# A change to a kernel

A Trainium2 kernel in raw Bass. Each change is traced through the code before it is run; then its result is given, and at the end why.

## The inputs

From the reference program:

~~~python
D_MODEL = 1024
BATCH = 1
SEQ = 128
DEPTH = 2
DEC_BATCH = 1
DEC_SEQ = 256
PAST_LEN = 128
GRID_W = 64
Q_BLOCK = 128
RET_CHUNK = 128
ROPE_BASE = 10000.0
EPS = 1e-6
MLA_HEADS = 8
MLA_NOPE = 64
MLA_ROPE = 32
MLA_V = 64
MLA_Q_LORA = 384
MLA_KV_LORA = 256
GQA_HEADS = 8
GQA_KV_HEADS = 2
GQA_HD = 64
RET_HEADS = 4
RET_DK = 64
RET_DV = 128
DIFF_HEADS = 4
DIFF_D = 64
DIFF_DV = 128
N_BRANCH = 4
BRANCH_W = 512
N_EXPERTS = 32
TOP_K = 4
N_GROUPS = 4
TOPK_GROUPS = 2
EXPERT_FF = 256
SHARED_FF = 256
ROUTE_SCALE = 2.5
IN_COLS = (MLA_Q_LORA + MLA_KV_LORA + MLA_ROPE
           + (GQA_HEADS + 2 * GQA_KV_HEADS) * GQA_HD
           + RET_HEADS * (2 * RET_DK + 2 * RET_DV)
           + DIFF_HEADS * (4 * DIFF_D + DIFF_DV)
           + N_BRANCH * D_MODEL)
kernel_name = "hybrid_diffusion_prefix_trunk_step"
~~~

The reference program's inputs, by name, type and shape:

~~~text
x_prompt: float32 [1, 128, 1024]
x_sample: float32 [1, 256, 1024]
cache_mla_ckv: float32 [1, 2, 128, 256]
cache_mla_kpe: float32 [1, 2, 128, 32]
cache_gqa_k: float32 [1, 2, 128, 2, 64]
cache_gqa_v: float32 [1, 2, 128, 2, 64]
cache_diff_k: float32 [1, 2, 128, 4, 2, 64]
cache_diff_v: float32 [1, 2, 128, 4, 128]
state_ret: float32 [1, 2, 2, 4, 64, 128]
c: float32 [1, 1024]
c_ctx: float32 [1024]
w_mod: float32 [2, 1024, 6144]
b_mod: float32 [2, 6144]
g_pre1: float32 [2, 1024]
g_post1: float32 [2, 1024]
g_pre2: float32 [2, 1024]
g_post2: float32 [2, 1024]
w_in: float32 [2, 1024, 8608]
g_mla_q: float32 [2, 384]
w_mla_uq: float32 [2, 384, 768]
g_mla_kv: float32 [2, 256]
w_mla_ukv: float32 [2, 256, 1024]
g_gqa_q: float32 [2, 64]
g_gqa_k: float32 [2, 64]
ret_decay: float32 [2, 2, 4]
g_ret: float32 [2, 512]
diff_lambda: float32 [2, 4, 64]
g_diff: float32 [2, 128]
w_br: float32 [2, 4, 512, 1024]
w_out: float32 [2, 1024, 1024]
w_router: float32 [2, 1024, 32]
b_router: float32 [2, 32]
w_exp_gu: float32 [2, 32, 1024, 512]
w_exp_down: float32 [2, 32, 256, 1024]
w_sh_gu: float32 [2, 1024, 512]
w_sh_down: float32 [2, 256, 1024]
~~~

## The kernel

This version passes the check below. Parts that the changes do not touch are left out, as marked.

~~~python
import math
from contextlib import ExitStack
import numpy as np
import concourse.bass as bass
from concourse import mybir
P = 128
D = 1024
KD = D // P
T = 3
DEPTH = 2
F32 = mybir.dt.float32
U32 = mybir.dt.uint32
# ... lines 13 to 17 left out
C = 512
Q_LORA, KV_LORA, M_ROPE, M_NOPE, M_V, M_HEADS = 384, 256, 32, 64, 64, 8
M_HD = M_NOPE + M_ROPE
HALF = M_HEADS // 2
HD, G_HEADS, G_KV = 64, 8, 2
R_HEADS, R_DK, R_DV = 4, 64, 128
F_HEADS, F_DV = 4, 128
NE, TOPK, NG, TOPG, FF = 32, 4, 4, 2, 256
# ... lines 26 to 29 left out
SEG = {}
# ... lines 31 to 36 left out
ZC = _at
SEGS = list(SEG)
Z_CQ, Z_CKV, Z_KPE = 0, Q_LORA, Q_LORA + KV_LORA
Z_GQ, Z_GK = SEG["gq"][0], SEG["gkv"][0]
# ... lines 41 to 54 left out
K_ID, K_DF, K_DB, K_MF, K_MB, K_C64 = 0, 128, 256, 384, 512, 640
# ... lines 56 to 89 left out
        self.number, self.taker, self.rank, self.banks, self.before = {}, {}, {}, {}, {}
        self.taken = {"act": 0, "dve": 0}
        self.last = {}
    def add(self, key, taker, bank=None):
        assert key not in self.number
        self.number[key] = len(self.number)
        self.taker[key] = taker
        self.taken[taker] += 1
        self.rank[key] = self.taken[taker]
        self.banks[key] = self.number[key] % 8 if bank is None else bank
        self.before[key] = self.last.get(self.banks[key])
        self.last[self.banks[key]] = key
    def filled(self, key):
        return self.number[key] + 1
    def bank(self, key):
        return self.banks[key]
# ... lines 106 to 111 left out
def plan_jobs():
    jobs = PsumJobs()
# ... lines 114 to 187 left out
            jobs.add(("out", c, t), "act")
    for k in range(KD):
        jobs.add(("h2", k), "act")
    for t in range(T):
# ... lines 192 to 203 stand in the diff
    for i in range(2):
        for h in range(2):
            jobs.add(("xt", i, h), ("act", "dve")[h], BANK_XT + h)
    jobs.add(("gu", 0), "dve", BANK_GU)
# ... lines 208 to 211 left out
NT = NE + MORE + 1
BANK_XT, BANK_GU, BANK_AT, BANK_Y = 0, 2, 4, 5
STEP = (("xt0", "act"), ("xt1", "dve"), ("gu", "dve"), ("aT", "act"), ("y0", "act"), ("y1", "dve"))
TURN_JOBS, TURN_TAKEN = 2 * len(STEP), 6
JOBS = plan_jobs()
SLOTS = 3
SLOT = KD * C
RAW, HIGHS = 4, 2
PIECE = 4 * C
SPLITS = [("z", s, h) for s in SEGS for h in range(2)]
# ... lines 222 to 225 left out
SPLITS, PIECES = SPLITS + _gates + _out, PIECES + _gates + _out
OUT_PIECES = len(SPLITS) - len(_out)
PIECE_AT = {key: i for i, key in enumerate(PIECES)}
# ... lines 229 to 237 left out
def trunk(nc, a):
    J = JOBS
    with ExitStack() as ctx:
        def sb(name, n, parts=P):
            return ctx.enter_context(nc.sbuf_tensor(name, [parts, n], F32))
        def sb_twice(name, n):
            at = -(-nc.sbuf_base // 32) * 32
# ... lines 245 to 248 left out
        zf = sb("zf", 13824)
# ... lines 250 to 269 left out
        vm = sb("vm", 4 * M_HEADS * M_V)
# ... lines 271 to 284 left out
        psum = ctx.enter_context(nc.psum_tensor("psum", [P, 8, C], F32))
# ... lines 286 to 298 left out
        S = dict(zip(names + landed_names, sems))
# ... lines 300 to 305 left out
        def cview(at, n):
            return const[:, at:at + n]
        ident = cview(K_ID, P)
        xv = x[:, :].rearrange("p (t n) -> p t n", t=T)
        hTv = hT[:, :].rearrange("p (k n) -> p k n", k=KD)
# ... lines 311 to 319 left out
        qTv = qT[:, :].rearrange("p (s b n) -> p s b n", s=2, b=4)
        kTv = kT[:, :].rearrange("p (s b n) -> p s b n", s=2, b=4)
# ... lines 322 to 327 left out
        kfb = km[:, :].rearrange("p (t h f d) -> p t h f d", t=T, h=R_HEADS, f=2)
# ... lines 329 to 344 left out
        gtmp = kTv[:, 1, 3]
# ... lines 346 to 348 left out
        m_row = z[:, :, Z_M:Z_M + D]
        acc = zf[:, 0:3 * D].rearrange("p (t n) -> p t n", t=T)
        xn2 = zf[:, 3 * D:6 * D].rearrange("p (t n) -> p t n", t=T)
# ... lines 352 to 357 stand in the diff
        xg = zf[:, 7680:9728].rearrange("p (s n) -> p s n", s=2)
        xT = zf[:, 9728:11776].rearrange("p (s k n) -> p s k n", s=2, k=KD)
        yrow = zf[:, 11776:13824].rearrange("p (s n) -> p s n", s=2)
        ybuf = zf[:, 7680:13824].rearrange("p (s n) -> p s n", s=6)
        slot_f, weight, slot_u = vm[:, 1024:1036], vm[:, 1036:1048], vm[:, 1048:1060].bitcast(U32)
        token_f, token_u = vm[:, 1060:1063], vm[:, 1063:1066].bitcast(U32)
        tokens = vm[:, 1068:1068 + NT].bitcast(U32)
        index = vm[:, 1120:1122].bitcast(U32)
# ... lines 366 to 371 stand in the diff
        rt = Pb[:, :].rearrange("p (s t e) -> p s t e", s=12, t=T)
        R_EXP, R_SC, R_SEL, R_RANK, R_COMB, R_MSEL, R_TOP, R_GRP, R_POS, R_SLOT, R_TMP, R_ROW = range(12)
        def mod_weights(m):
            at = m % SLOTS * SLOT
            return W[:, at:at + SLOT].rearrange("p (k n) -> p k n", k=KD)
        def piece_size(key):
            return {"uq": (3, HALF * M_HD), "ukv": (2, C)}.get(key[0], (4, SEG[key[1]][1] if key[0] == "z" else C))
        def piece(key, tensor=W):
            k, n = piece_size(key)
            at = PIECE_AT[key] % RAW * PIECE
            return tensor[:, at:at + k * n].rearrange("p (k n) -> p k n", k=k)
        def high(j, tensor=Wr):
            k, n = piece_size(SPLITS[j])
            at = (RAW + j % HIGHS) * PIECE
# ... lines 386 to 390 left out
        def expert_gu(s):
            return W[:, s * SLOT:(s + 1) * SLOT].rearrange("p (k n) -> p k n", k=KD)
        def expert_dn(s):
            return W[:, 2 * SLOT + s * SLOT // 2:2 * SLOT + (s + 1) * SLOT // 2].rearrange("p (k n) -> p k n", k=2)
# ... lines 395 to 398 left out
        def filled(key):
            return S["psum_filled"], J.filled(key)
        def emptied(key):
            return S["act_emptied" if J.taker[key] == "act" else "dve_emptied"], J.rank[key]
        def bank(key, n=C, parts=slice(0, P)):
            return psum[parts, J.bank(key), 0:n]
# ... lines 405 to 412 left out
        def in_turn(turn, e, name):
            order = [(i, n) for i in range(2) for n, _ in STEP]
            at = order.index((e, name))
# ... lines 416 to 432 left out
            def link(ins):
                n[0] += 1
                ins.then_inc(sem, 1)
                eng.wait_ge(sem, n[0])
# ... lines 437 to 452 left out
        def keys_of(t):
            return (0,) if t == 0 else (1, 2, 3)
        def queries(g, h, t):
            if g in ("ma", "mb"):
                return qTv[0:M_HD, 0 if g == "ma" else 1, h, t * P:(t + 1) * P]
            return qTv[64 * (h % 2):64 * (h % 2) + 64, 0, h // 2, t * P:(t + 1) * P]
        def keys(g, h, t):
            cols = slice(0, P) if t == 0 else slice(P, 4 * P)
            if g in ("ma", "mb"):
                return kTv[0:M_HD, 0 if g == "ma" else 1, h, cols]
            return kTv[64 * (h % 2):64 * (h % 2) + 64, 0, h // (G_HEADS // G_KV), cols]
# ... lines 464 to 476 left out
        with nc.Block() as block:
# ... lines 478 to 486 left out
            def _(act):
                act.wait_ge(silc_in, 32)
                nc.scalar.activation(silT[:, :], silT[:, :], ACT.Silu).then_inc(silc_ready, 1)
                act.wait_ge(silc_ready, 1)
                act.wait_ge(zeros_ready, 1)
                act.dma_start(a["y_slots"].rearrange("(p i) n -> p i n", i=NT)[:, NE:, :],
                              vm[:, None, 0:D].to_broadcast([P, NT - NE, D])).then_inc(zeros_out, 16)
            @block.vector
            def _(dve):
                nc.vector.memset(vm[:, 0:D], 0.0).then_inc(zeros_ready, 1)
        with nc.Fori(0, DEPTH) as l:
            with nc.Block() as block:
                @block.sync
                def _(sp):
                    for m in range(12):
                        if m >= SLOTS:
                            sp.wait_ge(*filled(("mod", m - SLOTS)))
                        sp.dma_start(mod_weights(m), rows(a["w_mod"], l)[:, m * C:(m + 1) * C].rearrange("(k p) n -> p k n", p=P)
                                     ).then_inc(landed(("mod", m))[0], 16)
                    def source(key):
# ... lines 507 to 510 left out
                        half = slice(key[-1] * 4 * P, (key[-1] + 1) * 4 * P)
                        if kind == "z":
                            at, n = SEG[key[1]]
                            return rows(a["w_in"], l)[half, at:at + n]
                        if kind == "gl":
                            at = ZC + key[1] * D + c * C
# ... lines 517 to 520 left out
                    for i, key in enumerate(PIECES):
                        sp.wait_ge(*(piece_used(PIECES[i - RAW]) if i >= RAW else filled(("mod", 9 + i // 2))))
                        sp.dma_start(piece(key), source(key).rearrange("(k p) n -> p k n", p=P)).then_inc(landed(key)[0], 16)
                    def load_gate_up(s, src):
                        sp.dma_start(expert_gu(s), src.rearrange("(k p) n -> p k n", p=P)).then_inc(S[f"gu_landed{s}"], 16)
# ... lines 526 to 543 left out
                    def write_rows(turn, e, less=(0, 0)):
# ... lines 545 to 548 left out
                        dst = a["y_slots"].rearrange("(p i) n -> p i n", i=NT)[:, bass.ds(turn * 2 + e, 1), :].rearrange("p o n -> p (o n)")
# ... lines 550 to 568 left out
                def _(pool):
# ... lines 570 to 596 left out
                    for kt in range(4):
                        src = tile_rows(c_gk, Z_GK, G_KV * HD, kt).rearrange("p (k d) -> p k d", d=HD)
# ... lines 599 to 675 left out
                def _(act):
# ... lines 677 to 690 left out
                    for buf, name in ((c_ckv, "cache_mla_ckv"), (c_kpe, "cache_mla_kpe"), (c_gk, "cache_gqa_k"),
                                      (c_gv, "cache_gqa_v"), (c_dk, "cache_diff_k"), (c_dv, "cache_diff_v")):
                        src = a[name][0][bass.ds(l, 1)]
                        src = src.rearrange({3: "o s n -> (o s) n", 4: "o s k d -> (o s) (k d)",
                                             5: "o s h c d -> (o s) (h c d)"}[len(a[name].shape) - 1])
                        dma(buf[:, :], src)
                    for r in range(2):
                        src = a["state_ret"][0][bass.ds(l, 1)].rearrange("o r h k v -> (o r) k h v")[r]
# ... lines 699 to 741 left out
                    def empty_z(s, t):
                        at, n = SEG[s]
# ... lines 744 to 746 left out
                    for j in range(Z_PIECES):
                        _, s, half = SPLITS[j]
# ... lines 749 to 757 left out
                    def softmax_maps(g):
                        m = MAPS[g]
                        for i in range(len(m) + 3):
                            if i < len(m):
# ... lines 762 to 768 left out
                                nc.scalar.activation(Pb[:, (i % 3) * 384:(i % 3) * 384 + n], bank(("S",) + key, n), ACT.Exp,
                                                     bias=nmax[:, i % 4:i % 4 + 1], scale=1.0,
                                                     accum_out=rsum[:, i % 4:i % 4 + 1]).then_inc(S["act_emptied"], 1)
                            if 2 <= i < len(m) + 2 and J.taker[("PT",) + m[i - 2]] == "act":
                                empty_turned(i - 2, m)
                    def empty_turned(i, m):
# ... lines 775 to 779 left out
                        nc.scalar.activation(PTb[:, (i % 2) * 384:(i % 2) * 384 + n], bank(key, n),
                                             ACT.Copy).then_inc(S["act_emptied"], 1)
                    for c, g in enumerate(("ma", "mb")):
                        for t in range(T):
# ... lines 784 to 786 left out
                            nc.scalar.activation(qmv[:, t], bank(("qm", c, t), 384).rearrange("p (h d) -> p h d", h=HALF),
                                                 ACT.Copy).then_inc(S["act_emptied"], 1)
                        for h in range(HALF):
# ... lines 790 to 792 left out
                            nc.scalar.activation(qTv[0:M_HD, c, h, :], bank(("mqT", c, h), 384, slice(0, M_HD)), ACT.Copy,
                                                 scale=M_HD ** -0.5).then_inc(S["act_emptied"], 1)
                        softmax_maps(g)
                    for b in range(4):
                        act.wait_ge(*filled(("gqT", b)))
                        nc.scalar.activation(qTv[:, 0, b, :], bank(("gqT", b), 384), ACT.Copy,
                                             scale=HD ** -0.5).then_inc(S["act_emptied"], 1)
# ... lines 800 to 805 left out
                    for b in range(4):
                        act.wait_ge(*filled(("dqT", b)))
                        nc.scalar.activation(qTv[:, 1, b, :], bank(("dqT", b), 384), ACT.Copy,
                                             scale=HD ** -0.5).then_inc(S["act_emptied"], 1)
                    m = MAPS["d"]
                    for i in range(len(m) + 2):
                        if i < len(m):
                            n = P * len(keys_of(m[i][2]))
                            for w in range(2):
# ... lines 815 to 821 left out
                                nc.scalar.activation(Pb[:, s * 384:s * 384 + n], bank((("S1", "S2")[w],) + m[i], n), ACT.Exp,
                                                     bias=nmax[:, r:r + 1], scale=1.0,
                                                     accum_out=rsum[:, r:r + 1]).then_inc(S["act_emptied"], 1)
                        if 1 <= i < len(m) + 1:
                            empty_turned(i - 1, m)
                        if i >= 2:
# ... lines 828 to 831 left out
                            if i >= 4:
                                act.wait_ge(S["act_emptied"], J.rank[("O",) + m[i - 4]])
                            nc.scalar.activation(c_ckv[:, (i % 2) * F_DV:(i % 2 + 1) * F_DV], bank(("O",) + key, F_DV), ACT.Square,
                                                 accum_out=stat[:, 12 + t * 4 + h:13 + t * 4 + h]).then_inc(S["act_emptied"], 1)
                    for j in range(Z_PIECES, Z_PIECES + HIGHS):
                        split_high(j)
                    for b in range(2):
                        act.wait_ge(*filled(("rqT", b)))
                        nc.scalar.activation(qTv[:, 0, b, :], bank(("rqT", b), 384), ACT.Copy).then_inc(S["act_emptied"], 1)
                    for b in range(2):
                        act.wait_ge(*filled(("rkT", b)))
                        nc.scalar.activation(qTv[:, 0, 2 + b, :], bank(("rkT", b), 384), ACT.Copy).then_inc(S["act_emptied"], 1)
                    for h in range(R_HEADS):
                        act.wait_ge(*filled(("qfbT", h)))
                        nc.scalar.activation(qfbT[:, h, :], bank(("qfbT", h), 384), ACT.Copy).then_inc(S["act_emptied"], 1)
                    for t in range(T):
                        act.wait_ge(*filled(("R", t)))
# ... lines 849 to 852 left out
                        ins.then_inc(S["act_emptied"], 1)
# ... lines 854 to 861 left out
                    def gate(n, c, t):
# ... lines 863 to 866 left out
                        nc.scalar.activation(gs[i % 4], bank(("gl", n, c, t)), ACT.Sigmoid).then_inc(S["act_emptied"], 1)
                    for j in range(Z_PIECES, OUT_PIECES):
                        kind, n, c, half = SPLITS[j]
                        if (kind, c, half) == ("gl", 0, 0):
                            for k in range(4):
                                act.wait_ge(*filled(("oT", n, k)))
                                nc.scalar.activation(oT_split[0][:, k], bank(("oT", n, k), 384), ACT.Copy).then_inc(S["oT_high"], 1)
# ... lines 874 to 879 left out
                    for k in range(KD):
                        act.wait_ge(*filled(("mgT", k)))
                        nc.scalar.activation(merged_split[0][:, k], bank(("mgT", k), 384), ACT.Copy).then_inc(S["mgT_high"], 1)
                    def empty_out(c, t):
                        act.wait_ge(*filled(("out", c, t)))
                        nc.scalar.activation(m_row[:, t, c * C:(c + 1) * C], bank(("out", c, t)), ACT.Copy).then_inc(S["act_emptied"], 1)
                    for j in range(OUT_PIECES, len(SPLITS)):
                        _, c, half = SPLITS[j]
# ... lines 888 to 901 left out
                    for t in range(T):
                        act.wait_ge(*filled(("hrow", t, 1)))
                        nc.scalar.activation(xn2[:, t, C:], bank(("hrow", t, 1)), ACT.Copy).then_inc(S["act_emptied"], 1)
                    act.wait_ge(*filled(("route",)))
                    nc.scalar.activation(rt[:, R_EXP], bank(("route",), T * NE).rearrange("p (t e) -> p t e", t=T), ACT.Exp,
                                         scale=-1.0).then_inc(S["act_emptied"], 1)
                    act.dma_start(a["slot_tokens"].rearrange("(p i) o -> p (i o)", i=NT), a["no_tokens"]).then_inc(S["table_reset"], 16)
                    for t in range(T):
# ... lines 910 to 923 stand in the diff
                    act.wait_ge(*filled(("gu", 0)))
                    nc.scalar.activation(silu[:, 0, :], psum[:, BANK_GU, 0:FF], ACT.Silu).then_inc(S["silu_ready"], 1)
                    turns = turns_of(act)
                    def steps(turn, last=False):
                        for e in range(2):
                            less = LESS["filled"][e] if last else 0
                            if not last:
                                act.wait_ge(*job_filled(turn, e, "xt0"))
                                nc.scalar.activation(xT[:, e, 0:4].rearrange("p k n -> p (k n)"), psum[:, BANK_XT, :],
                                                     ACT.Copy).then_inc(S["act_emptied"], 1)
                            if not (last and e == 1):
                                act.wait_ge(*job_filled(turn, e, "gu", 2 if last else 0))
                                nc.scalar.activation(silu[:, 1 - e, :], psum[:, BANK_GU + 1 - e, 0:FF], ACT.Silu).then_inc(S["silu_ready"], 1)
                            act.wait_ge(*job_filled(turn, e, "aT", less))
                            nc.scalar.activation(aT[:, e].rearrange("p f n -> p (f n)"), psum[:, BANK_AT, 0:FF],
                                                 ACT.Copy).then_inc(S["act_emptied"], 1)
                            act.wait_ge(*job_filled(turn, e, "y0", less))
                            act.wait_ge(S[f"y_written{e}"], turn * 16 + 16)
                            nc.scalar.activation(yrow[:, e, 0:C], psum[:, BANK_Y, :], ACT.Copy).then_inc(S["act_emptied"], 1)
# ... lines 943 to 949 left out
                def _(dve):
# ... lines 951 to 959 left out
                    def empty(key, dst, src):
                        dve.wait_ge(*filled(key))
                        V.tensor_copy(dst, src).then_inc(S["dve_emptied"], 1)
# ... lines 963 to 989 left out
                    for m in range(12):
                        dve.wait_ge(*filled(("mod", m)))
                        cols = modrow[:, m * C:(m + 1) * C]
                        V.tensor_tensor(cols, cols, bank(("mod", m), C, slice(0, 2)), ALU.add).then_inc(S["dve_emptied"], 1)
# ... lines 994 to 1033 left out
                    def norm_low_rank(c):
                        at, n, g, done = ((Z_CQ, Q_LORA, "q", "cq_ready"), (Z_CKV, KV_LORA, "kv", "ckv_ready"))[c]
# ... lines 1036 to 1063 left out
                    for kt in range(4):
                        src = c_kpe[:, :] if kt == 1 else z[:, (0, None, 1, 2)[kt], Z_KPE:Z_KPE + M_ROPE]
# ... lines 1066 to 1098 left out
                            V.tensor_copy(vmv[:, kt, c * HALF:(c + 1) * HALF, :], both[:, :, M_NOPE:]).then_inc(S["dve_emptied"], 1)
# ... lines 1100 to 1114 left out
                    for dst, at, q in ((qfb, Z_RQ, 0), (kfb, Z_RK, 2)):
                        src = z[:, :, at:at + R_HEADS * R_DK].rearrange("p t (h d) -> p t h d", h=R_HEADS)
# ... lines 1117 to 1149 left out
                    dve.wait_ge(*filled(("KV", 1)))
                    V.tensor_tensor(state2[0:64], state1[0:64], psum[0:64, J.bank(("KV", 1)), :].rearrange("p (h v) -> p h v", h=R_HEADS),
                                    ALU.add).then_inc(S["dve_emptied"], 1)
                    dve.wait_ge(*filled(("KV", 2)))
                    V.tensor_tensor(state1[64:128], state1[64:128], psum[64:128, J.bank(("KV", 2)), :].rearrange("p (h v) -> p h v", h=R_HEADS),
                                    ALU.add).then_inc(S["dve_emptied"], 1)
                    dve.wait_ge(*emptied(("KV", 2)))
                    V.tensor_copy(state1[0:64], state0v[0:64]).then_inc(S["state_ready"], 1)
                    for t in range(T):
                        for odd in range(2):
                            key = ("A", t, odd)
                            dve.wait_ge(*filled(key))
                            V.tensor_tensor(AT[t][:, odd::2], bank(key, 2 * P).rearrange("p (h n) -> p h n", h=2), mask[:, odd::2],
                                            ALU.mult).then_inc(S["dve_emptied"], 1)
                    split_activations(h_split_gates, 2)
                    dve.wait_ge(*emptied(("R", T - 1)))
# ... lines 1166 to 1170 left out
                    def merge(n, c, t):
                        i = GATES.index((n, c, t))
                        dst = merged[:, t, c * C:(c + 1) * C]
                        dve.wait_ge(*emptied(("gl", n, c, t)))
                        dve.wait_ge(*filled(("br", n, c, t)))
                        V.tensor_tensor(dst if n == 0 else gtmp, bank(("br", n, c, t)), gs[i % 4],
                                        ALU.mult).then_inc(S["dve_emptied"], 1)
# ... lines 1178 to 1180 left out
                    for j in range(Z_PIECES, OUT_PIECES):
                        kind, n, c, half = SPLITS[j]
                        if (kind, c, half) == ("gl", 0, 0):
                            for k in range(4):
                                dve.wait_ge(S["oT_high"], 4 * n + k + 1)
                                V.tensor_tensor(oT_split[1][:, k], bank(("oT", n, k), 384), oT_split[0][:, k].bitcast(F32),
                                                ALU.subtract).then_inc(S["dve_emptied"], 1)
# ... lines 1188 to 1194 left out
                    for k in range(KD):
                        dve.wait_ge(S["mgT_high"], k + 1)
                        V.tensor_tensor(merged_split[1][:, k], bank(("mgT", k), 384), merged_split[0][:, k].bitcast(F32),
                                        ALU.subtract).then_inc(S["dve_emptied"], 1)
# ... lines 1199 to 1220 left out
                    dve.wait_ge(*emptied(("route",)))
# ... lines 1222 to 1257 left out
                    chosen = rt[:, R_TOP]
                    V.tensor_scalar(chosen, rt[:, R_RANK], float(TOPK), None, ALU.is_lt).then_inc(S["chosen_ready"], 1)
                    dve.wait_ge(S["chosen_ready"], 1)
                    link(V.tensor_tensor(rt[:, R_COMB], rt[:, R_SC], chosen, ALU.mult))
                    link(V.tensor_reduce(mu[:, 0:3], rt[:, R_COMB], AX, ALU.add))
                    link(V.reciprocal(mu[:, 0:3], mu[:, 0:3]))
                    link(V.scalar_tensor_tensor(rt[:, R_COMB], rt[:, R_COMB], ROUTE_SCALE,
                                                mu[:, 0:3, None].to_broadcast([P, T, NE]), ALU.mult, ALU.mult))
# ... lines 1266 to 1286 stand in the diff
                    link(V.tensor_scalar(q1, pos, float(P), None, ALU.is_ge))
                    link(V.tensor_scalar(q2, pos, float(2 * P), None, ALU.is_ge))
                    link(V.scalar_tensor_tensor(slot, pos, float(NT), iota[:, None, :].to_broadcast([P, T, NE]), ALU.mult, ALU.add))
                    link(V.scalar_tensor_tensor(rt[:, R_SEL, 0], row_base, float(NE - P * NT), iota, ALU.add, ALU.subtract))
                    link(V.tensor_tensor(tmp, q1, rt[:, R_SEL, 0:1].to_broadcast([P, T, NE]), ALU.mult))
# ... lines 1292 to 1298 left out
                    for src, dst in ((slot, slot_f), (rt[:, R_COMB], weight)):
                        link(V.tensor_tensor(val, hot, src[:, :, None, :].to_broadcast([P, T, TOPK, NE]), ALU.mult))
                        link(V.tensor_reduce(dst.rearrange("p (t k) -> p t k", t=T), val, AX, ALU.add))
                    for t in range(T):
                        ins = V.tensor_scalar(token_f[:, t:t + 1], const[:, K_POS + 3:K_POS + 4], float(t * P), None, ALU.add)
# ... lines 1304 to 1309 stand in the diff
                    j = iota[:, 0:MORE + 1, None].to_broadcast(shape)
                    link(V.tensor_tensor(within, row_base[:, None, :].to_broadcast(shape), j, ALU.is_le))
                    link(V.tensor_tensor(below, row_end[:, None, :].to_broadcast(shape), j, ALU.is_gt))
                    link(V.tensor_tensor(within, within, below, ALU.mult))
                    link(V.tensor_tensor(within, within, iota[:, None, :].to_broadcast(shape), ALU.mult))
                    link(V.tensor_copy(expert_f[:, 0:NE], iota))
                    link(V.tensor_reduce(expert_f[:, NE:NT], within, AX, ALU.add))
                    link(V.tensor_scalar(tmp[:, 0, 0:6], iota[:, 0:12:2], row_end[:, NE - 1:NE], None, ALU.is_lt))
                    link(V.tensor_reduce(turns_f, tmp[:, 0, 0:6], AX, ALU.add))
# ... lines 1319 to 1326 stand in the diff
                    product(BANK_GU, 0, T + 1)
                    turns = turns_of(dve)
                    def steps(turn, last=False):
                        for e in range(2):
                            less = LESS["filled"][e] if last else 0
                            if not last:
                                dve.wait_ge(*job_filled(turn, e, "xt1"))
                                V.tensor_copy(xT[:, e, 4:8].rearrange("p k n -> p (k n)"), psum[:, BANK_XT + 1, :]).then_inc(S["dve_emptied"], 1)
# ... lines 1335 to 1338 left out
                            V.tensor_copy(yrow[:, e, C:], psum[:, BANK_Y + 1, :]).then_inc(S["dve_emptied"], 1)
# ... lines 1340 to 1342 left out
                    for i in range(T * TOPK):
                        dve.wait_ge(S[f"y_landed{i % 6}"], 16 * (i // 6 + 1))
                        V.scalar_tensor_tensor(acc[:, i // TOPK], ybuf[:, i % 6], weight[:, i:i + 1], acc[:, i // TOPK], ALU.mult,
                                               ALU.add).then_inc(S["summed"], 1)
                        dve.wait_ge(S["summed"], i + 1)
                    residual(acc, 1, 5)
                @block.tensor
                def _(pe):
# ... lines 1351 to 1357 stand in the diff
                    def turn_rows(key, sources, n=P):
                        bank_free(key)
                        for i, src in enumerate(sources):
                            ins = nc.tensor.transpose(psum[0:n, J.bank(key), i * P:(i + 1) * P], src, ident)
# ... lines 1362 to 1374 stand in the diff
                        for k in range(KD):
                            col = (q * KD + k) * 2
                            ins = nc.tensor.transpose(psum[:, J.bank(("modT",)), col:col + 2], modrow[:, at + k * P:at + (k + 1) * P],
                                                      const[0:2, K_ID:K_ID + 2])
                    ins.then_inc(S["psum_filled"], 1)
# ... lines 1380 to 1382 left out
                    pe.wait_ge(*emptied(("h1", KD - 1)))
                    def project_split(j, src, k0):
# ... lines 1385 to 1389 left out
                        for t in range(T):
# ... lines 1391 to 1397 left out
                            if last:
                                ins.then_inc(S["psum_filled"], 1)
# ... lines 1400 to 1411 left out
                    def softmax_maps(g):
                        m = MAPS[g]
                        for i in range(len(m) + 3):
# ... lines 1415 to 1421 stand in the diff
                                base = (j % 3) * 384
                                turn_rows(("PT",) + m[j], [Pb[:, base + b * P:base + (b + 1) * P] for b in range(len(keys_of(m[j][2])))])
                            if i >= 3:
                                weigh_values(m[i - 3], (i - 3) % 2)
                    def weigh_values(mp, s):
                        key = ("O",) + mp
# ... lines 1428 to 1434 stand in the diff
                        if c == 0:
                            pe.wait_ge(*emptied(("cqT", 2)))
                        pe.wait_ge(*landed(("uq", c)))
# ... lines 1438 to 1471 left out
                    for i in range(len(m) + 2):
                        if i < len(m):
                            _, h, t = m[i]
                            cols = slice(0, P) if t == 0 else slice(P, 4 * P)
                            for s in range(2):
# ... lines 1477 to 1483 stand in the diff
                            pe.wait_ge(S["pd_ready"], j + 1)
                            base = (j % 2) * 384
                            turn_rows(("PT",) + m[j], [Pb[:, base + b * P:base + (b + 1) * P] for b in range(len(keys_of(m[j][2])))])
# ... lines 1487 to 1495 left out
                    def retained(t, h):
                        return z[:, t, Z_RV + h * R_DV:Z_RV + (h + 1) * R_DV]
                    def part(key, h):
                        return psum[:, J.bank(key), h * P:(h + 1) * P]
# ... lines 1500 to 1506 stand in the diff
                        for odd in range(2):
                            key = ("A", t, odd)
# ... lines 1509 to 1515 stand in the diff
                    for t in range(T):
                        bank_free(("R", t))
                        pe.wait_ge(*emptied(("A", t, 1)))
                        for h in range(R_HEADS):
# ... lines 1520 to 1526 stand in the diff
                            pe.wait_ge(S["head_normed"], n - 1)
                        for k in range(4):
                            turn_rows(("oT", n, k), [z[:, t, OUT_COLS[n] + k * P:OUT_COLS[n] + (k + 1) * P] for t in range(T)])
                        pe.wait_ge(S["h_split"], 2)
                        for c in range(2):
                            for half in range(2):
# ... lines 1533 to 1538 left out
                    pe.wait_ge(*emptied(("mgT", KD - 1)))
# ... lines 1540 to 1542 left out
                    for k in range(KD):
                        turn_rows(("h2", k), [xn2[:, t, k * P:(k + 1) * P] for t in range(T)])
                    pe.wait_ge(*emptied(("h2", KD - 1)))
                    for t in range(T):
                        for c in range(2):
# ... lines 1548 to 1598 stand in the diff
                        for h in range(2):
                            bank_free(("xt", i, h))
                        turn_gathered(i)
                    pe.wait_ge(*emptied(("xt", 0, 0)))
# ... lines 1603 to 1606 left out
                    pe.wait_ge(S["act_emptied"], J.taken["act"])
                    pe.wait_ge(S["dve_emptied"], J.taken["dve"])
                    turns = turns_of(pe)
                    def steps(turn, last=False):
                        for e in range(2):
# ... lines 1612 to 1619 left out
                            if not (last and e == 1):
                                if last:
                                    pe.wait_ge(*job_emptied(*before, "xt0"))
                                    pe.wait_ge(*job_emptied(*before, "xt1"))
                                pe.wait_ge(S[f"gu_landed{1 - e}"], turn * 16 + 32)
# ... lines 1625 to 1637 stand in the diff
            nc.gpsimd.dma_reset(range(sems[0].num, sems[-1].num + 1))
            nc.gpsimd.sem_clear(range(sems[0].num, sems[-1].num + 1))
            nc.all_engine_barrier()
        with nc.Block() as block:
# ... lines 1642 to 1654 left out
def kernel(**inputs):
# ... lines 1656 to 1661 left out
    arrays.update(consts=consts, earlier=earlier, lam_init=lam_init, no_tokens=no_tokens)
# ... lines 1663 to 1665 left out
    a["y_slots"] = nc.dram_tensor("y_slots", (P * NT, D), F32, kind="Internal").ap()
# ... lines 1667 to 1671 left out
~~~

## The check

Each version is built for the chip and then run in the instruction-level simulator with its race detector on. The run must end, and the outputs must be finite and agree with the reference within bounds. A version can fail by a data race, a semaphore race, a deadlock, NaN or inf, wrong values, a read of memory that it has not written, or a refusal by the build. The simulator fills memory that was never written with NaN and refuses most reads of bytes that still belong to an earlier tile.

## Change 1, to the kernel above

~~~diff
--- before.py
+++ after.py
@@ -192,12 +192,10 @@
         for c in range(2):
             jobs.add(("hrow", t, c), "act" if c else "dve")
     jobs.add(("route",), "act")
-    jobs.add(("gu", "s", 0), "dve")
     for t in range(T):
-        if t == T - 1:
-            jobs.add(("place",), "dve")
-        if t + 1 < T:
-            jobs.add(("gu", "s", t + 1), "dve")
+        jobs.add(("gu", "s", t), "dve")
+    jobs.add(("place",), "act")
+    for t in range(T):
         jobs.add(("aT", "s", t), "act")
         jobs.add(("y", "s", t, 0), "dve")
         jobs.add(("y", "s", t, 1), "dve")
@@ -352,6 +350,8 @@
         av = zf[:, 6144:6656].rearrange("p (s n) -> p s n", s=2)
         silu = zf[:, 6656:7168].rearrange("p (s n) -> p s n", s=2)
         aT = zf[:, 7168:7680].rearrange("p (s f n) -> p s f n", s=2, f=2)
+        shared = zf[:, 6144:6912].rearrange("p (t n) -> p t n", t=T)
+        shared_T = zf[:, 6912:7680].rearrange("p (t f n) -> p t f n", t=T, f=2)
         cmp1 = zf[:, 7680:10752].rearrange("p (t i j) -> p t i j", t=T, i=NE)
         cmp2 = zf[:, 10752:13824].rearrange("p (t i j) -> p t i j", t=T, i=NE)
         cmpj = zf[:, 7680:10752].rearrange("p (t n) -> p t n", t=T)
@@ -366,6 +366,7 @@
         expert_f, expert_u = vm[:, 1124:1124 + NT], vm[:, 1172:1172 + NT].bitcast(U32)
         turns_f, turns_u = vm[:, 1220:1221], vm[:, 1221:1222].bitcast(U32)
         ones = vm[:, 1232:1360]
+        counted = vm[:, 1360:1360 + (T + 1) * NE]
         iota = const[:, K_IOTA:K_IOTA + NE]
         earlier = vm[:, 0:RANK_COLS]
         before = earlier.rearrange("p (i j) -> p i j", i=NE)
@@ -910,14 +911,15 @@
                         act.wait_ge(*emptied(("hrow", t, 0)))
                         act.wait_ge(*emptied(("hrow", t, 1)))
                         act.dma_start(a["token_rows"][t * P:(t + 1) * P, :], xn2[:, t, :]).then_inc(S["rows_out"], 16)
-                    for t in range(T + 1):
-                        if t < T:
-                            act.wait_ge(*filled(("gu", "s", t)))
-                            nc.scalar.activation(silu[:, t % 2, :], bank(("gu", "s", t), FF), ACT.Silu).then_inc(S["silu_ready"], 1)
-                        if t:
-                            act.wait_ge(*filled(("aT", "s", t - 1)))
-                            nc.scalar.activation(aT[:, (t - 1) % 2].rearrange("p f n -> p (f n)"), bank(("aT", "s", t - 1), FF),
-                                                 ACT.Copy).then_inc(S["act_emptied"], 1)
+                    for t in range(T):
+                        act.wait_ge(*filled(("gu", "s", t)))
+                        nc.scalar.activation(shared[:, t], bank(("gu", "s", t), FF), ACT.Silu).then_inc(S["silu_ready"], 1)
+                    act.wait_ge(*filled(("place",)))
+                    nc.scalar.activation(counted, bank(("place",), (T + 1) * NE), ACT.Copy).then_inc(S["act_emptied"], 1)
+                    for t in range(T):
+                        act.wait_ge(*filled(("aT", "s", t)))
+                        nc.scalar.activation(shared_T[:, t].rearrange("p f n -> p (f n)"), bank(("aT", "s", t), FF),
+                                             ACT.Copy).then_inc(S["act_emptied"], 1)
                     for i in range(2):
                         act.wait_ge(*filled(("xt", i, 0)))
                         nc.scalar.activation(xT[:, i, 0:4].rearrange("p k n -> p (k n)"), psum[:, BANK_XT, :], ACT.Copy).then_inc(S["act_emptied"], 1)
@@ -1266,21 +1268,13 @@
                     def product(gu, s, n):
                         dve.wait_ge(S["silu_ready"], n)
                         V.tensor_tensor(av[:, s], psum[:, gu, FF:2 * FF], silu[:, s], ALU.mult).then_inc(S["dve_emptied"], 1)
-                    product(J.bank(("gu", "s", 0)), 0, 1)
-                    product(J.bank(("gu", "s", 1)), 1, 2)
-                    for c in range(2):
-                        empty(("y", "s", 0, c), acc[:, 0, c * C:(c + 1) * C], bank(("y", "s", 0, c)))
-                    product(J.bank(("gu", "s", 2)), 0, 3)
-                    for c in range(2):
-                        empty(("y", "s", 1, c), acc[:, 1, c * C:(c + 1) * C], bank(("y", "s", 1, c)))
-                    counts = bank(("place",), (T + 1) * NE).rearrange("p (t e) -> p t e", t=T + 1)
+                    counts = counted.rearrange("p (t e) -> p t e", t=T + 1)
                     row_more, row_base, row_end = (rt[:, R_ROW, i] for i in range(3))
                     pos, slot, tmp = rt[:, R_POS], rt[:, R_SLOT], rt[:, R_TMP]
-                    dve.wait_ge(*filled(("place",)))
+                    dve.wait_ge(*emptied(("place",)))
                     link(V.tensor_scalar(pos, counts[:, 0:T], -1.0, None, ALU.add))
                     link(V.tensor_scalar(row_base, counts[:, T], float(2 * P), None, ALU.is_gt))
-                    V.scalar_tensor_tensor(row_more, counts[:, T], float(P), row_base, ALU.is_gt, ALU.add).then_inc(S["dve_emptied"], 1)
-                    dve.wait_ge(*emptied(("place",)))
+                    link(V.scalar_tensor_tensor(row_more, counts[:, T], float(P), row_base, ALU.is_gt, ALU.add))
                     link(V.tensor_tensor_scan(row_end, row_more, row_more, 0.0, ALU.add, ALU.max))
                     link(V.tensor_tensor(row_base, row_end, row_more, ALU.subtract))
                     q1, q2 = rt[:, R_GRP], rt[:, R_EXP]
@@ -1304,6 +1298,9 @@
                     link(ins)
                     V.tensor_copy(token_u, token_f)
                     V.tensor_copy(slot_u, slot_f).then_inc(S["slots_ready"], 1)
+                    for t in range(T):
+                        dve.wait_ge(S["silu_ready"], t + 1)
+                        V.tensor_tensor(shared[:, t], bank(("gu", "s", t))[:, FF:2 * FF], shared[:, t], ALU.mult).then_inc(S["dve_emptied"], 1)
                     within = zf[:, 12800:12800 + NE * (MORE + 1)].rearrange("p (j e) -> p j e", e=NE)
                     below = zf[:, 13312:13312 + NE * (MORE + 1)].rearrange("p (j e) -> p j e", e=NE)
                     shape = [P, MORE + 1, NE]
@@ -1319,8 +1316,9 @@
                     link(V.tensor_scalar(turns_f, turns_f, float(NE // 2), None, ALU.add))
                     V.tensor_copy(expert_u, expert_f)
                     V.tensor_copy(turns_u, turns_f).then_inc(S["tables_ready"], 1)
-                    for c in range(2):
-                        empty(("y", "s", 2, c), acc[:, 2, c * C:(c + 1) * C], bank(("y", "s", 2, c)))
+                    for t in range(T):
+                        for c in range(2):
+                            empty(("y", "s", t, c), acc[:, t, c * C:(c + 1) * C], bank(("y", "s", t, c)))
                     dve.wait_ge(S["tables_ready"], 1)
                     for i in range(2):
                         empty(("xt", i, 1), xT[:, i, 4:8].rearrange("p k n -> p (k n)"), psum[:, BANK_XT + 1, :])
@@ -1351,7 +1349,7 @@
                     def bank_free(key):
                         if J.before[key] is not None:
                             pe.wait_ge(*emptied(J.before[key]))
-                    def multiply(key, dst, pairs):
+                    def multiply(dst, pairs):
                         for i, (lhsT, rhs) in enumerate(pairs):
                             ins = nc.tensor.matmul(dst, lhsT, rhs, start=(i == 0), stop=(i == len(pairs) - 1))
                         return ins
@@ -1362,13 +1360,13 @@
                         ins.then_inc(S["psum_filled"], 1)
                     def project(key, t, w, at, n, k_tiles, src=hTv):
                         bank_free(key)
-                        multiply(key, bank(key, n), [(src[:, k, t * P:(t + 1) * P], w[:, k, at:at + n])
+                        multiply(bank(key, n), [(src[:, k, t * P:(t + 1) * P], w[:, k, at:at + n])
                                                      for k in range(k_tiles)]).then_inc(S["psum_filled"], 1)
                     for m in range(12):
                         pe.wait_ge(*landed(("mod", m)))
                         w = mod_weights(m)
                         bank_free(("mod", m))
-                        multiply(("mod", m), bank(("mod", m), C, slice(0, 2)),
+                        multiply(bank(("mod", m), C, slice(0, 2)),
                                  [(silTv[:, k, :], w[:, k, :]) for k in range(KD)]).then_inc(S["psum_filled"], 1)
                     pe.wait_ge(*emptied(("mod", 11)))
                     for q, at in enumerate((0, D, 3 * D, 4 * D)):
@@ -1415,7 +1413,7 @@
                             if i < len(m):
                                 key = ("S",) + m[i]
                                 bank_free(key)
-                                multiply(key, bank(key, P * len(keys_of(m[i][2]))), [(queries(*m[i]), keys(*m[i]))]).then_inc(S["psum_filled"], 1)
+                                multiply(bank(key, P * len(keys_of(m[i][2]))), [(queries(*m[i]), keys(*m[i]))]).then_inc(S["psum_filled"], 1)
                             if 2 <= i < len(m) + 2:
                                 j = i - 2
                                 pe.wait_ge(*emptied(("S",) + m[j]))
@@ -1428,7 +1426,7 @@
                         g, h, t = mp
                         bank_free(key)
                         pe.wait_ge(*emptied(("PT",) + mp))
-                        multiply(key, bank(key, F_DV if g == "d" else HD),
+                        multiply(bank(key, F_DV if g == "d" else HD),
                                  [(PTb[:, s * 384 + b * P:s * 384 + (b + 1) * P], values(g, h, kt))
                                   for b, kt in enumerate(keys_of(t))]).then_inc(S["psum_filled"], 1)
                     for c, g in enumerate(("ma", "mb")):
@@ -1477,7 +1475,7 @@
                                 half = slice(64 * s, 64 * s + 64)
                                 key = (("S1", "S2")[s],) + m[i]
                                 bank_free(key)
-                                multiply(key, bank(key, P * len(keys_of(t))), [(qTv[half, 1, h, t * P:(t + 1) * P], kTv[half, 1, h, cols])]
+                                multiply(bank(key, P * len(keys_of(t))), [(qTv[half, 1, h, t * P:(t + 1) * P], kTv[half, 1, h, cols])]
                                          ).then_inc(S["psum_filled"], 1)
                         if 1 <= i < len(m) + 1:
                             j = i - 1
@@ -1500,7 +1498,7 @@
                     for t in range(T):
                         bank_free(("KV", t))
                         for h in range(R_HEADS):
-                            ins = multiply(("KV", t), part(("KV", t), h), [(kfb[:, t, h].rearrange("p f d -> p (f d)"), retained(t, h))])
+                            ins = multiply(part(("KV", t), h), [(kfb[:, t, h].rearrange("p f d -> p (f d)"), retained(t, h))])
                         ins.then_inc(S["psum_filled"], 1)
                     pe.wait_ge(*emptied(("rkT", 1)))
                     for t in range(T):
@@ -1509,7 +1507,7 @@
                             bank_free(key)
                             for pair in range(2):
                                 half, cols = slice(64 * odd, 64 * odd + 64), slice(t * P, (t + 1) * P)
-                                ins = multiply(key, part(key, pair), [(qTv[half, 0, 2 + pair, cols], qTv[half, 0, pair, cols])])
+                                ins = multiply(part(key, pair), [(qTv[half, 0, 2 + pair, cols], qTv[half, 0, pair, cols])])
                             ins.then_inc(S["psum_filled"], 1)
                     pe.wait_ge(*emptied(("qfbT", R_HEADS - 1)))
                     pe.wait_ge(S["state_ready"], 1)
@@ -1520,7 +1518,7 @@
                             pairs = [(AT[t][:, h, :], retained(t, h))]
                             if t:
                                 pairs.append((qfbT[:, h, t * P:(t + 1) * P], (state1, state2)[t - 1][:, h, :]))
-                            ins = multiply(("R", t), part(("R", t), h), pairs)
+                            ins = multiply(part(("R", t), h), pairs)
                         ins.then_inc(S["psum_filled"], 1)
                     for n in range(NBR):
                         if n >= 2:
@@ -1548,51 +1546,47 @@
                             turn_rows(("hrow", t, c), [hTv[:, 4 * c + k, t * P:(t + 1) * P] for k in range(4)])
                     bank_free(("route",))
                     for t in range(T):
-                        ins = multiply(("route",), psum[:, J.bank(("route",)), t * NE:(t + 1) * NE],
+                        ins = multiply(psum[:, J.bank(("route",)), t * NE:(t + 1) * NE],
                                        [(hTv[:, k, t * P:(t + 1) * P], wr[:, k * NE:(k + 1) * NE]) for k in range(KD)])
                     ins.then_inc(S["psum_filled"], 1)
-                    def turn_product(dst, s):
+                    def turn_product(dst, product):
                         for f in range(2):
-                            ins = nc.tensor.transpose(psum[:, dst, f * P:(f + 1) * P], av[:, s, f * P:(f + 1) * P], ident)
+                            ins = nc.tensor.transpose(psum[:, dst, f * P:(f + 1) * P], product[:, f * P:(f + 1) * P], ident)
                         ins.then_inc(S["psum_filled"], 1)
-                    def down(dst, s, w, c):
-                        multiply(None, psum[:, dst, :], [(aT[:, s, f, :], expert_dn(w)[:, f, c * C:(c + 1) * C]) for f in range(2)]
-                                 ).then_inc(S["psum_filled"], 1)
-                    def shared_gate_up(t):
-                        bank_free(("gu", "s", t))
-                        multiply(None, bank(("gu", "s", t)), [(hTv[:, k, t * P:(t + 1) * P], expert_gu(1)[:, k, :]) for k in range(KD)]
+                    def down(dst, turned, w, c):
+                        multiply(psum[:, dst, :], [(turned[:, f, :], expert_dn(w)[:, f, c * C:(c + 1) * C]) for f in range(2)]
                                  ).then_inc(S["psum_filled"], 1)
                     pe.wait_ge(S["gu_landed1"], 16)
-                    shared_gate_up(0)
+                    for t in range(T):
+                        bank_free(("gu", "s", t))
+                        multiply(bank(("gu", "s", t)), [(hTv[:, k, t * P:(t + 1) * P], expert_gu(1)[:, k, :]) for k in range(KD)]
+                                 ).then_inc(S["psum_filled"], 1)
+                    pe.wait_ge(S["chosen_ready"], 1)
+                    pe.wait_ge(S["ones_ready"], 1)
+                    bank_free(("place",))
+                    chosen = rt[:, R_TOP]
+                    for q in range(T + 1):
+                        pairs = [(ones, chosen[:, b, :]) for b in range(min(q, T))]
+                        if q < T:
+                            pairs.append((cview(K_MF, P), chosen[:, q, :]))
+                        ins = multiply(psum[:, J.bank(("place",)), q * NE:(q + 1) * NE], pairs)
+                    ins.then_inc(S["psum_filled"], 1)
                     pe.wait_ge(S["dn_landed1"], 16)
                     for t in range(T):
-                        if t == T - 1:
-                            pe.wait_ge(S["chosen_ready"], 1)
-                            pe.wait_ge(S["ones_ready"], 1)
-                            bank_free(("place",))
-                            chosen = rt[:, R_TOP]
-                            for q in range(T + 1):
-                                pairs = [(ones, chosen[:, b, :]) for b in range(min(q, T))]
-                                if q < T:
-                                    pairs.append((cview(K_MF, P), chosen[:, q, :]))
-                                ins = multiply(None, psum[:, J.bank(("place",)), q * NE:(q + 1) * NE], pairs)
-                            ins.then_inc(S["psum_filled"], 1)
-                        if t + 1 < T:
-                            shared_gate_up(t + 1)
                         pe.wait_ge(*emptied(("gu", "s", t)))
                         bank_free(("aT", "s", t))
-                        turn_product(J.bank(("aT", "s", t)), t % 2)
+                        turn_product(J.bank(("aT", "s", t)), shared[:, t])
                         pe.wait_ge(*emptied(("aT", "s", t)))
                         for c in range(2):
                             bank_free(("y", "s", t, c))
-                            down(J.bank(("y", "s", t, c)), t % 2, 1, c)
+                            down(J.bank(("y", "s", t, c)), shared_T[:, t], 1, c)
                     def turn_gathered(s):
                         for h in range(2):
                             for k in range(4):
                                 ins = nc.tensor.transpose(psum[:, BANK_XT + h, k * P:(k + 1) * P], xg[:, s, (4 * h + k) * P:(4 * h + k + 1) * P], ident)
                             ins.then_inc(S["psum_filled"], 1)
                     def gate_up(s):
-                        multiply(None, psum[:, BANK_GU + s, :], [(xT[:, s, k, :], expert_gu(s)[:, k, :]) for k in range(KD)]
+                        multiply(psum[:, BANK_GU + s, :], [(xT[:, s, k, :], expert_gu(s)[:, k, :]) for k in range(KD)]
                                  ).then_inc(S["psum_filled"], 1)
                     for i in range(2):
                         pe.wait_ge(S[f"x_landed{i}"], 16)
@@ -1625,13 +1619,13 @@
                                 gate_up(1 - e)
                             pe.wait_ge(*job_emptied(*before, "gu", gone))
                             pe.wait_ge(*job_emptied(*before, "aT", gone))
-                            turn_product(BANK_AT, e)
+                            turn_product(BANK_AT, av[:, e])
                             pe.wait_ge(*job_emptied(turn, e, "aT", less["act"]))
                             pe.wait_ge(S[f"dn_landed{e}"], turn * 16 + 16 * (e + 1))
                             pe.wait_ge(*job_emptied(*before, "y0", gone))
-                            down(BANK_Y, e, e, 0)
+                            down(BANK_Y, aT[:, e], e, 0)
                             pe.wait_ge(*job_emptied(*before, "y1", gone))
-                            down(BANK_Y + 1, e, e, 1)
+                            down(BANK_Y + 1, aT[:, e], e, 1)
                     with pe.Fori(0, turns - 1) as turn:
                         steps(turn)
                     steps(turns - 1, last=True)
~~~

### Trace

1. The hunks, in order.
   - plan_jobs: numbers become gu s 0..2, place, then aT/y per t; place moves from "dve" to "act".
   - New views: `shared` is zf 6144:6912, `shared_T` is zf 6912:7680, `counted` is vm 1360:1488.
   - ACT: three Silus into `shared`, a copy of place into `counted`, three aT copies into `shared_T`.
   - DVE: early products and y empties removed; counts come from `counted`; the row_more op becomes a `link`.
   - DVE: products into `shared` after `slots_ready`; all six y empties after `tables_ready` is incremented.
   - PE: `multiply` loses `key`; `turn_product` and `down` take views; gate-ups run first, then place, then aT/y.

2. Job order against issue order. With gu s 0 numbered b, the numbers are gu b, b+1, b+2; place b+3; aT0 b+4; y00 b+5; y01 b+6; aT1 b+7; y10 b+8; y11 b+9; aT2 b+10; y20 b+11; y21 b+12. PE issues three gate-ups, place, then aT, y0, y1 for each t, each with one psum_filled increment on its last instruction. `filled` = number+1 therefore agrees. ACT's ranks run route, place, aT0, aT1, aT2, xt; its code does place, then the aT copies, then xt (Silu increments only silu_ready). DVE's ranks run gu 0..2, y00..y21, xt; its code does three products, six empties, then xt. The ranks hold.

3. PSUM banks, modulo 8. y10 lands on gu s 0's bank, y11 on gu s 1's, aT2 on gu s 2's, y20 on place's, y21 on aT0's. Each is preceded by `bank_free(key)`, which waits on the previous taker: DVE's product for the first three, ACT's copy for the last two. Does gu's ACT reader escape that wait? DVE's product waits `silu_ready, t + 1`, so Silu has finished before the product begins, and the two engines never read one bank together. The Trainium skill's PSUM page names even two readers on one bank as a collision; this wait separates them. Silu of gu s 0 may run beside the matmul of gu s 1, but those are different banks.

4. Can the new order deadlock? PE needs `chosen_ready` and `ones_ready` before place. DVE reaches chosen_ready after `emptied(("route",))`, which ACT supplies before its Silus. DVE then waits `emptied(("place",))`: ACT must pass three gu fills, all issued by PE before place, then place itself. DVE goes on to slots_ready and the products. PE waits gu s 0, writes aT0, waits for ACT's copy, writes y00 and y01. For t=1 it needs gu s 1 and gu s 0 emptied; for t=2 gu s 2, place and aT0. No y has to be emptied before y21, which matters because DVE empties y only after the tables. The xt jobs then wait on their previous bank users and on x_landed, whose source follows slots_ready; DVE empties y before it waits for xt. No cycle appears. The SP and Pool waits are left out, but keyed waits follow the new plan.

5. `shared` in zf. ACT now writes 6144:6400 right after gu s 0 fills, while DVE is still ranking; previously DVE wrote `av` there after its own ranking. Is anything alive there? `acc` is 0:3072, `xn2` 3072:6144, `cmp1`, `cmp2` and `cmpj` begin at 7680. Old z columns were consumed before xn2 was transposed into h2, and gu s 0 needs those transposes emptied. DVE's visible scratch is rt, mu, vm and the cmp range. The bytes are free.

6. Handover of `shared`, t=0, 1, 2. ACT writes 6144:6400, 6400:6656, 6656:6912 and increments silu_ready to 1, 2, 3. DVE waits t+1, multiplies in place and increments dve_emptied. PE waits `emptied(("gu", "s", t))` before `turn_product`. The product has one PSUM input and one SBUF input, fp32 to SBUF, with exactly coinciding in-place ranges. ACT's three back-to-back increments come from one strict FIFO engine, so no other increment can satisfy an earlier wait.

7. `shared_T`: ACT writes 6912:7168, 7168:7424, 7424:7680 after `filled(("aT", "s", t))`; PE waits `emptied(("aT", "s", t))` before `down`. A separate slice per t removes any reuse question inside the block.

8. Overlap with the old names afterwards. `silu[:, 0]` is 6656:6912, equal to `shared[:, 2]`. ACT writes it after gu 0 fills, a later psum_filled count than aT2, so PE's read is over. `av[:, 0]` equals `shared[:, 0]`; DVE writes it after silu_ready 4, downstream of the same count. `silu[:, 1]` equals `shared_T[:, 0]`, read by PE for y00 and y01; its write waits for a turn's gu fill after gu 0. `aT[:, 0]` equals `shared_T[:, 1]`, read in y10 and y11, again earlier in PE's order; the Trainium skill says matmuls start and complete in program order. `T + 1` = 4 is still the right silu_ready count.

9. `counted`. vm has 4*8*64 = 2048 columns; `ones` ends at 1360, where `counted` begins, and `counted` ends at 1488. Old values there were last read by PE long before route filled, which ACT has waited for. ACT fills all 128 columns, (T+1)*NE = 128, from four 32-column matmul groups. DVE waits `emptied(("place",))`, now ACT's increment attached to that copy. The removed inc/wait pair also ordered row_more before the scan; the new `link` increments and waits, so that order remains.

10. DVE's unlinked neighbours. `token_u` and `slot_u` copies precede the products, which touch only PSUM and `shared`. `within` and `below` at 12800 and beyond follow with links as before. The y empties write acc 0:3072, distinct from the tables; `dve.wait_ge(S["tables_ready"], 1)` still stands after them, and the later accumulation is held by y_landed waits. row_base is read after its link.

11. PE hunks. Every visible `multiply` call drops its first argument consistently, and `key` was unused in the body. `down(..., aT[:, e], e, c)` and `turn_product(BANK_AT, av[:, e])` select the same bytes as before. Place now runs after three gate-ups, but `chosen` is not overwritten: DVE's writes before place fills go to R_COMB and mu.

12. Totals. DVE loses one job and ACT gains one; the final waits use `J.taken[...]`, so they adjust. The turn helpers are partly left out, though visible calls go through the plan. Riskiest access: ACT's early Silu into 6144:6912, closed by h2 having consumed z and by every scratch view starting elsewhere. Second is the later reuse of those bytes as silu and av, closed by the gu 0 fill count. No fault was met; the forecast is a pass.

Verdict before the run: it passes the check (chance of passing: 87 in 100).

### Result

The version passed the check.

## Why change 1 passed

A near version failed with a data race:

~~~text
RaceCondition: Single-core race (core 0)
READ(zf) without proper synchronization with prior op WRITE(zf) which is Activation instruction #415, but this READ is only synchronized with Activation instructions through #410.
Prior Instruction I-2127 : ACT Activation wait:S[psum_filled]>=406 out=[dt.float32@zf_set+6144:[[13824, 128], [1, 256]]] in=[dt.float32@psum_set+2560:[[4096, 128], [1, 256]], 0, 1, 0] func=ActivationFunctionType.Silu  update:S[silu_ready]++1
[cut]
~~~

From that version to this one:

~~~diff
--- before.py
+++ after.py
@@ -195,5 +195,5 @@
     for t in range(T):
         jobs.add(("gu", "s", t), "dve")
-    jobs.add(("place",), "dve")
+    jobs.add(("place",), "act")
     for t in range(T):
         jobs.add(("aT", "s", t), "act")
@@ -367,4 +367,5 @@
         turns_f, turns_u = vm[:, 1220:1221], vm[:, 1221:1222].bitcast(U32)
         ones = vm[:, 1232:1360]
+        counted = vm[:, 1360:1360 + (T + 1) * NE]
         iota = const[:, K_IOTA:K_IOTA + NE]
         earlier = vm[:, 0:RANK_COLS]
@@ -914,4 +915,6 @@
                         act.wait_ge(*filled(("gu", "s", t)))
                         nc.scalar.activation(shared[:, t], bank(("gu", "s", t), FF), ACT.Silu).then_inc(S["silu_ready"], 1)
+                    act.wait_ge(*filled(("place",)))
+                    nc.scalar.activation(counted, bank(("place",), (T + 1) * NE), ACT.Copy).then_inc(S["act_emptied"], 1)
                     for t in range(T):
                         act.wait_ge(*filled(("aT", "s", t)))
@@ -1266,12 +1269,11 @@
                         dve.wait_ge(S["silu_ready"], n)
                         V.tensor_tensor(av[:, s], psum[:, gu, FF:2 * FF], silu[:, s], ALU.mult).then_inc(S["dve_emptied"], 1)
-                    counts = bank(("place",), (T + 1) * NE).rearrange("p (t e) -> p t e", t=T + 1)
+                    counts = counted.rearrange("p (t e) -> p t e", t=T + 1)
                     row_more, row_base, row_end = (rt[:, R_ROW, i] for i in range(3))
                     pos, slot, tmp = rt[:, R_POS], rt[:, R_SLOT], rt[:, R_TMP]
-                    dve.wait_ge(*filled(("place",)))
+                    dve.wait_ge(*emptied(("place",)))
                     link(V.tensor_scalar(pos, counts[:, 0:T], -1.0, None, ALU.add))
                     link(V.tensor_scalar(row_base, counts[:, T], float(2 * P), None, ALU.is_gt))
-                    V.scalar_tensor_tensor(row_more, counts[:, T], float(P), row_base, ALU.is_gt, ALU.add).then_inc(S["dve_emptied"], 1)
-                    dve.wait_ge(*emptied(("place",)))
+                    link(V.scalar_tensor_tensor(row_more, counts[:, T], float(P), row_base, ALU.is_gt, ALU.add))
                     link(V.tensor_tensor_scan(row_end, row_more, row_more, 0.0, ALU.add, ALU.max))
                     link(V.tensor_tensor(row_base, row_end, row_more, ALU.subtract))
~~~

The rule comes from the code: `emptied` waits for a job's rank on one count per engine, so an engine must increment in the order in which `jobs.add` ranks its jobs. DVE now empties the shared products late, after `slots_ready`, although it needs `place` much earlier.

The line that keeps this right is `jobs.add(("place",), "act")`, together with ACT's copy into `counted`, which increments `act_emptied`. On ACT, `place` is ranked after `route` and before the `aT` jobs, and the code runs in that order. DVE's remaining jobs, three products and then six `y` copies, also match their ranks.

In the near version `place` was a "dve" job ranked behind the three `("gu", "s", t)` jobs, but `row_more` incremented `dve_emptied` before any product. That single increment met `emptied(("gu", "s", 0))`. The message names I-2127, the Silu that writes 256 columns at zf+6144, which is `shared[:, 0]`. The part shown does not name the reader, likely PE's transpose in `turn_product`.

By the code, DVE's own wait on `emptied(("place",))` there would also have been three increments short, a hang (not run).

On a chip. No chip run of this version is shown, and a pass in the simulator leaves that open.

The trace in hindsight. The forecast was right. Step 2 decided it: it matched the rank order of ACT's and DVE's increments to the code, the rule the near version broke.

Step 5 is false in "`cmp1`, `cmp2` and `cmpj` begin at 7680": `cmp2` is `zf[:, 10752:13824]`. Its conclusion stands, since 10752 also lies past `shared_T`'s end at 7680.

Step 12 ranks the early Silu's reuse of zf as riskiest; the near run shows that the place of `place` in the rank order mattered more.

Step 5's claim on old z columns, step 4's SP and Pool waits and step 12's turn helpers rested on left-out lines. The pass settles them for the simulator only.

To carry over. When a change delays some of an engine's jobs that share one counting semaphore, list that engine's increments in code order against the planned ranks. One job done early can satisfy another job's wait.
